# A change to a kernel

A Trainium2 kernel in raw Bass. Each change is traced through the code before it is run; then its result is given, and at the end why.

## The inputs

From the reference program:

~~~python
D_MODEL = 1024
BATCH = 1
SEQ = 2048
DEPTH = 1
DEC_BATCH = 8
DEC_SEQ = 8
PAST_LEN = 16384
PAGE_SIZE = 128
MIX_WIDTH = D_MODEL
POOL_WIDTH = MIX_WIDTH // 2
SSM_WIDTH = MIX_WIDTH - POOL_WIDTH
POOL_WINDOWS = (2, 4, 8, 16)
N_POOL_GROUPS = len(POOL_WINDOWS)
POOL_GROUP = POOL_WIDTH // N_POOL_GROUPS
POOL_BUF = max(POOL_WINDOWS) - 1
SSM_GROUP = 16
N_SSM_GROUPS = SSM_WIDTH // SSM_GROUP
SSM_STATE = 64
DT_MIN = 1e-3
DT_MAX = 1e-1
N_EXPERT_GROUPS = 4
EXPERTS_PER_GROUP = 4
N_EXPERTS = N_EXPERT_GROUPS * EXPERTS_PER_GROUP
EXPERT_TOP_K = 2
EXPERT_HIDDEN = 256
N_MOD = 6
EPS = 1e-6
kernel_name = 'hybrid_pool_s5_hmoe_adaln_step'
~~~

The reference program's inputs, by name, type and shape:

~~~text
x_prompt: float32 [1, 2048, 1024]
x_sample: float32 [8, 8, 1024]
c_prompt: float32 [1, 1024]
c_sample: float32 [8, 1024]
state_pool: float32 [1, 8, 15, 512]
state_ssm_re: float32 [1, 8, 32, 64]
state_ssm_im: float32 [1, 8, 32, 64]
w_ada: float32 [1, 1024, 6144]
b_ada: float32 [1, 6144]
norm1_g: float32 [1, 1024]
w_in: float32 [1, 1024, 1024]
pool_w: float32 [1, 4, 128, 128]
pool_scale: float32 [1, 512]
ssm_a_re: float32 [1, 32, 64]
ssm_a_im: float32 [1, 32, 64]
ssm_log_dt: float32 [1, 32]
ssm_b_re: float32 [1, 32, 64, 16]
ssm_b_im: float32 [1, 32, 64, 16]
ssm_c_re: float32 [1, 32, 16, 64]
ssm_c_im: float32 [1, 32, 16, 64]
ssm_d: float32 [1, 32, 16]
glu_w: float32 [1, 512, 512]
glu_b: float32 [1, 512]
w_out: float32 [1, 1024, 1024]
norm2_g: float32 [1, 1024]
router_w1: float32 [1, 1024, 4]
router_b1: float32 [1, 4]
router_w2: float32 [1, 4, 1024, 4]
router_b2: float32 [1, 4, 4]
exp_w_gate: float32 [1, 16, 1024, 256]
exp_w_up: float32 [1, 16, 1024, 256]
exp_w_down: float32 [1, 16, 256, 1024]
final_norm_g: float32 [1024]
~~~

## The kernel

This version passes the check below. Parts that the changes do not touch are left out, as marked.

~~~python
from contextlib import ExitStack
import numpy as np
import concourse.bass as bass
from concourse import mybir
F32 = mybir.dt.float32
F32R = mybir.dt.float32r
I32 = mybir.dt.int32
BF16 = mybir.dt.bfloat16
ALU = mybir.AluOpType
ACT = mybir.ActivationFunctionType
AX_X = mybir.AxisListType.X
P = 128
D = 1024
KD = D // P
HALF = D // 2
QH = HALF // P
TP = 2048
NSEQ = 8
LSEQ = 8
TS = NSEQ * LSEQ
TOK = TP + TS
ROWS = NSEQ + 1
BLK = 512
NBLK = TP // BLK
TPB = BLK // P
STEP = 8
NCH = TOK // STEP
PCH = TP // STEP
LOG_CH = PCH.bit_length() - 1
G = 32
GH = 16
NS = 64
PAIRS = G // 2
BUF = 15
# ... lines 35 to 46 left out
    def link(self, ins):
        self.n += 1
        ins.then_inc(self.sem, 1)
        self.eng.wait_ge(self.sem, self.base + self.n)
class Core:
# ... lines 52 to 56 left out
    def sb(self, stack, name, shape, dt=F32):
# ... lines 58 to 60 left out
        at, full = self.top, f"{self.stage}_{name}"
# ... lines 62 to 108 left out
CP = 2
# ... lines 110 to 113 left out
CW = ADA2_W // 4
def front(k, a, T, u_pool, u_d, mod_d, mix_d, vb_d, cl_d, kk_d):
# ... lines 116 to 118 left out
    with ExitStack() as st:
# ... lines 120 to 132 left out
        U = k.over("U", [P, G, NCH], "junk")
        VB = k.over("VB", [P, 2, PAIRS, P], "junk", skip=G * NCH * 4)
        T.U, T.VB, T.at, T.end = U, VB, k.where["junk"], k.where["junk"] + G * NCH * 4 + 2 * PAIRS * P * 4
        hf = k.sb(st, "hf", [P, 2, BLK])
        c_sb = k.over("c_sb", [ROWS, D], "hf")
        ust = k.sb(st, "ust", [P, 2, BLK])
# ... lines 139 to 141 left out
        brow = k.over("brow", [PAIRS, 2, 2 * GH * NS], "w_lo", skip=2 * G * NS * 4)
        t4 = k.sb(st, "t4", [P, 4, CP * (STEP + 1) * GH])
        WB = k.sb(st, "WB", [P, 2, CP, P])
        tst = k.sb(st, "tst", [P, 2, BLK])
        CL = k.sb(st, "CLst", [P, 2, CP, (STEP + 1) * GH])
        hs_hi = k.over("hs_hi", [P, KD, TS], "CLst", F32R)
        u_s = k.over("u_s", [TS, 2, HALF], "tst")
        zu = k.sb(st, "zu", [P, 2, BUF + BLK])
        x_smp = k.over("x_smp", [TS, D], "zu")
        zw = k.sb(st, "zw", [P, 2, BUF + BLK])
# ... lines 152 to 156 left out
        hs_lo = k.over("hs_lo", [P, KD, TS], "pst", F32R)
# ... lines 158 to 160 left out
        sfac = k.over("sfac", [P, 2, KD * NSEQ], "zw", skip=BLK * 4)
        ssx = k.sb(st, "ssx", [TS, 4])
        PWR = k.sb(st, "PWR", [P, 2, STEP, PAIRS])
        B = k.sb(st, "B", [P, 2, PAIRS, GH])
# ... lines 165 to 174 left out
        tail = k.sb(st, "tail", [P, QH, BUF])
# ... lines 176 to 181 left out
        psX = k.ps(st, "psX", [P, 2, BLK])
        psC = k.ps(st, "psC", [P, BLK])
        names = ("c_in", "tab_in", "c3_in", "b3_in", "d3_in", "pw_in", "small_in", "b2_in0", "b2_in1",
# ... lines 185 to 191 stand in the diff
        raw1_in = [k.sem(f"fr_raw1_in{i}") for i in range(4)]
        raw2_in = [k.sem(f"fr_raw2_in{i}") for i in range(2)]
        w_in = [k.sem(f"fr_w_in{i}") for i in range(2)]
        ust_out = [k.sem(f"fr_ust_out{i}") for i in range(2)]
        tst_out = [k.sem(f"fr_tst_out{i}") for i in range(2)]
        x_s = a["x_sample"].rearrange("b t d -> (b t) d")
        u_v = u_d.rearrange("(s h) g c -> s g h c", h=GH)
        GB, CB = P // GH, BLK // STEP
        NA = KD
        VB_AT = {1: 0, 5: 1}
        KK_AT = {4: 0, 7: 1}
# ... lines 203 to 209 stand in the diff
            return FILL0 + 2 * c + 1
        def t_steps(m):
            return (2 * (m - 3), 2 * (m - 3) + 1) if 3 <= m <= 6 else ()
        with nc.Block() as block:
            @block.sync
            def _(sp):
# ... lines 216 to 222 left out
                for i, n in enumerate(("ssm_c_re", "ssm_c_im")):
                    sp.dma_start(crow[:, i, :].rearrange("h (g p) -> h g p", g=G),
# ... lines 225 to 252 left out
                def ada_second(n):
                    j, t = divmod(n, KD)
                    c0 = 2 * D + j * ADA2_W
                    if n >= 2:
                        sp.wait_ge(s["ada2_mm"], n - 1)
                    sp.dma_start(raw2[:, n % 2, :], ada[t, :, c0:c0 + ADA2_W]).then_inc(raw2_in[n % 2], 16)
                def bias_second(j):
                    if j >= 2:
                        sp.wait_ge(s["a2_ev"], j - 1)
                    for c in range(4):
                        c0 = 2 * D + j * ADA2_W + c * CW
                        sp.dma_start(b2[CR * c:CR * c + CR, j % 2, :], a["b_ada"][:, c0:c0 + CW].broadcast_to([CR, CW])
                                     ).then_inc(s[f"b2_in{j % 2}"], 16)
                def mod_store(j):
                    sp.wait_ge(s["a2_ev"], j + 1)
                    for c in range(4):
                        c0 = 2 * D + j * ADA2_W + c * CW
                        sp.dma_start(mod_d[:, c0:c0 + CW], modrow[CR * c:CR * c + ROWS, j % 2, :]).then_inc(s[f"mod_out{j % 2}"], 16)
                def vb_store(c):
                    f = vb_fill(c)
                    sp.wait_ge(s["x_evac"], f + 1)
                    src = tst[:, f % 2, :].rearrange("p (i k n) -> p i k n", i=2, k=CP)
                    dst = vb_d if c < VB_KEEP else VB
                    sp.dma_start(dst[:, :, c * CP:(c + 1) * CP, :], src).then_inc(tst_out[f % 2], 16)
                def kk_store(c):
                    f = kk_fill(c)
                    sp.wait_ge(s["kk_add"], c + 1)
                    for i in range(4):
                        sp.dma_start(kk_d[:, 4 * c + i, :], tst[CR * i:CR * i + GH, f % 2, 0:P]).then_inc(tst_out[f % 2], 16)
                def cl_store(c):
                    sp.wait_ge(s["cl_ready"], c + 1)
                    sp.dma_start(cl_d[:, :, c * CP:(c + 1) * CP, :], CL[:]).then_inc(s["cl_out"], 16)
                def x_load(b):
# ... lines 286 to 302 stand in the diff
                    sp.dma_start(U[:, gs, NCH - CB:NCH], u_d[:, gs, NCH - CB:NCH]).then_inc(s["u_last"], 16)
# ... lines 304 to 310 stand in the diff
                    c1 = NSEQ + (NBLK - 1) * CB
                    sp.dma_start(U[:, :, 0:c1], u_d[:, :, 0:c1]).then_inc(s["u_last"], 16)
                    sp.wait_ge(tst_out[1], 16 * VB_KEEP)
                    sp.dma_start(VB[:, :, 0:VB_KEEP * CP, :], vb_d[:, :, 0:VB_KEEP * CP, :]).then_inc(s["vb_out"], 16)
# ... lines 315 to 319 left out
                for b in range(NBLK):
                    for m in range(KD):
                        sp.wait_ge(s["u_evac"], 8 * b + m + 1)
# ... lines 323 to 337 stand in the diff
                            mod_store(b - 1)
                            if b + 1 < ADA2_N:
                                bias_second(b + 1)
# ... lines 341 to 347 left out
                        if m == 7:
                            if b + 2 < NBLK:
# ... lines 350 to 352 left out
                sp.wait_ge(s["tail_ok"], 1 + QH * NBLK)
                sp.dma_start(u_pool[:, 0:BUF].rearrange("(q p) j -> p q j", p=P), tail[:]).then_inc(s["tail_out"], 16)
# ... lines 355 to 357 left out
                sp.wait_ge(s["p_out"], 16 * QH * NBLK)
                sp.wait_ge(s["cl_out"], 16 * NCK)
                for u in range(2):
# ... lines 361 to 367 stand in the diff
            def _(pool):
                ch = Chain(pool, s["pool_step"])
                pool.memset(k.ident[:], 0.0).then_inc(s["ident_ok"], 1)
# ... lines 371 to 378 left out
                for b in range(NBLK):
                    for q, w in enumerate(WINDOWS):
                        n = 4 * b + q
                        u = zu[:, q % 2]
                        pool.wait_ge(s["u_evac"], 8 * b + q + 1)
                        ch.link(pool.tensor_copy(u[:, 0:BUF], tail[:, q, :]))
                        pool.tensor_copy(tail[:, q, :], u[:, BLK:BLK + BUF]).then_inc(s["tail_ok"], 1)
                        if b == 0 and q == 0:
                            pool.wait_ge(s["mod_sb"], 1)
                        zc, lag, slot = u, 1, 0
                        while lag < w:
                            zn, b0 = zw[:, slot % 2], 2 * lag - 1
                            ch.link(pool.tensor_tensor(zn[:, b0:], zc[:, b0:], zc[:, b0 - lag:BUF + BLK - lag], ALU.add))
                            zc, lag, slot = zn, 2 * lag, slot + 1
                        h = BUF
                        if b == 0:
                            if q == 0:
                                pool.wait_ge(s["cnt_ok"], 1)
                            h = BUF + 16
                            pool.tensor_tensor(zc[:, BUF:h], zc[:, BUF:h], cnt[:, q, :], ALU.mult).then_inc(s["pool_step"], 1)
# ... lines 399 to 403 left out
                        pool.tensor_tensor(pooled[:], zc[:, BUF:], u[:, BUF:], ALU.subtract).then_inc(s["pooled_ok"], 1)
                        pool.wait_ge(s["pooled_ok"], n + 1)
            @block.tensor
            def _(pe):
# ... lines 408 to 414 left out
                def ada_second(n):
                    j, t = divmod(n, KD)
                    pe.wait_ge(raw2_in[n % 2], 16 * (n // 2 + 1))
                    if t == 0:
                        pe.wait_ge(s["mod_sb"], 1)
                        if j:
                            pe.wait_ge(s["a2_ev"], j)
# ... lines 422 to 424 left out
                    mm.then_inc(s["ada2_mm"], 1)
                def turn(b, t, rows, tiles):
# ... lines 427 to 430 left out
                    if b == 1 and t == 0:
                        pe.wait_ge(s["s_ev"], 2)
# ... lines 433 to 436 left out
                def product(b, m):
# ... lines 438 to 441 left out
                    if 8 * b + m >= 2:
                        pe.wait_ge(s["u_evac"], 8 * b + m - 1)
                    elif m == 0:
                        pe.wait_ge(s["hs_lo"], 1)
# ... lines 446 to 449 left out
                def sample_product(n):
# ... lines 451 to 454 left out
                    mm.then_inc(s["s_mm"], 1)
                def sample_turn():
                    pe.wait_ge(s["us_done"], 2)
# ... lines 458 to 460 left out
                    mm.then_inc(s["us_turn"], 1)
                def fill(f):
                    if f >= 2:
                        pe.wait_ge(s["x_evac"], f - 1)
                    return psX[:, f % 2, :]
                def vb_turn(c):
                    x = fill(vb_fill(c))
                    pe.wait_ge(s["wb_ready"], c + 1)
# ... lines 469 to 471 left out
                    mm.then_inc(s["x_fill"], 1)
                def kk_product(c):
# ... lines 474 to 481 left out
                    mm.then_inc(s["x_fill"], 1)
                def pooled_product(b, q):
                    n = 4 * b + q
                    if n == 0:
                        pe.wait_ge(s["pw_in"], 32)
                        pe.wait_ge(s["us_done"], 2)
# ... lines 488 to 502 left out
                mm.then_inc(s["x_fill"], 1)
                pe.wait_ge(s["c3_in"], 32)
                x = fill(1)
                for i in range(2):
                    for p in range(PAIRS):
                        c0 = (i * PAIRS + p) * GH
                        mm = pe.transpose(x[:, c0:c0 + GH], crow[:, i, p * P:(p + 1) * P], idt[0:GH, 0:GH])
                mm.then_inc(s["x_fill"], 1)
                pe.wait_ge(s["b3_in"], 32)
                x = fill(2)
                for i in range(2):
                    for h in range(GH):
                        c0 = (i * GH + h) * PAIRS
                        mm = pe.transpose(x[:, c0:c0 + PAIRS], brow[:, i, :].rearrange("k (q h) -> k h q", h=GH)[:, h],
                                          idt[0:PAIRS, 0:PAIRS])
                mm.then_inc(s["x_fill"], 1)
# ... lines 519 to 522 left out
                pe.wait_ge(s["xs_norm"], 1)
                for t in range(KD):
                    mm = pe.transpose(psM[:, 0, t * TS:(t + 1) * TS], x_smp[:, t * P:(t + 1) * P], idt[0:TS, 0:TS])
                mm.then_inc(s["xs_turn"], 1)
# ... lines 527 to 532 left out
                pe.wait_ge(s["hs_lo"], 1)
# ... lines 534 to 536 left out
                for b in range(NBLK):
                    for m in range(KD):
                        product(b, m)
                        ada_second(8 * b + m)
                        if b == 0 and m == 0:
                            pe.wait_ge(s["w_l"], 8)
                            pe.wait_ge(s["us_done"], 1)
# ... lines 544 to 552 left out
                        for t in t_steps(m):
                            if b + 1 < NBLK:
                                turn(b + 1, t, P, TPB)
            @block.scalar
            def _(act):
# ... lines 558 to 569 left out
                def modulate(b, t):
# ... lines 571 to 573 left out
                    if b == 1 and t == 0:
                        act.wait_ge(s["hs_lo"], 1)
                    act.activation(hf[:, t % 2, :], psT[:, t % 2, :], ACT.Identity, bias=B1[:, t, 0:1],
                                   scale=A1[:, t, 0:1]).then_inc(s["hf_done"], 1)
                def evac(b, m):
                    act.wait_ge(s["mm_done"], 8 * b + m + 1)
                    if m < QH:
                        if 4 * b + m >= 2:
                            act.wait_ge(s["pooled_ok"], 4 * b + m - 1)
# ... lines 583 to 593 stand in the diff
                        act.wait_ge(tst_out[f % 2], 16 * parts * ((f - FILL0) // 2))
                    act.copy(tst[:, f % 2, 0:w], psX[:, f % 2, 0:w]).then_inc(s["x_evac"], 1)
                def pooled_out(b, q):
# ... lines 597 to 607 left out
                act.wait_ge(s["x_fill"], 1)
                act.copy(sm[:, 0:3, :].rearrange("p a k -> p (a k)"), psX[:, 0, 0:3 * PAIRS]).then_inc(s["x_evac"], 1)
                act.wait_ge(s["x_fill"], 2)
                act.copy(C[:].rearrange("p a k h -> p (a k h)"), psX[:, 1, :]).then_inc(s["x_evac"], 1)
                act.wait_ge(s["x_fill"], 3)
                for i in range(2):
                    ins = act.copy(B[:, i].rearrange("p k h -> p h k"),
                                   psX[:, 0, i * GH * PAIRS:(i + 1) * GH * PAIRS].rearrange("p (h k) -> p h k", h=GH))
                ins.then_inc(s["x_evac"], 1)
# ... lines 617 to 628 left out
                for h in range(2):
                    act.wait_ge(w_in[h], 16)
                    for j in range(4):
                        act.copy(w_hi[:, 2 * j:2 * j + 2, h * BLK:(h + 1) * BLK], wraw[h][:, 2 * j:2 * j + 2, :]
                                 ).then_inc(s["w_h"], 1)
                act.wait_ge(s["s_mm"], 1)
                act.copy(u_s[:, 0, :], psC[0:TS, :]).then_inc(s["us_done"], 1)
                for b in range(NBLK):
                    for m in range(KD):
                        evac(b, m)
                        if b == 0 and m == 0:
                            act.wait_ge(s["s_mm"], 2)
                            act.copy(u_s[:, 1, :], psC[0:TS, :]).then_inc(s["us_done"], 1)
# ... lines 642 to 648 stand in the diff
                            if b + 1 < NBLK:
                                norm(b + 1, P, TPB)
                        if m - 1 in VB_AT:
# ... lines 652 to 656 left out
                        if b + 1 < NBLK:
# ... lines 658 to 661 left out
            def _(dve):
# ... lines 663 to 714 left out
                def more_powers():
# ... lines 716 to 722 left out
                    for j in range(STEP):
                        ins = dve.tensor_copy(PWR[:, :, STEP - 1 - j, :], PW[:, :, j, :])
# ... lines 725 to 738 left out
                def input_rows():
                    dve.wait_ge(s["x_evac"], 3)
# ... lines 741 to 749 left out
                def vb_chunk(c):
                    ks = slice(c * CP, (c + 1) * CP)
                    if c:
                        dve.wait_ge(s["x_fill"], vb_fill(c - 1) + 1)
# ... lines 754 to 760 left out
                    dve.sem_inc(s["wb_ready"], 1)
                def cl_chunk(c):
                    ks = slice(c * CP, (c + 1) * CP)
                    if c:
                        dve.wait_ge(s["x_fill"], kk_fill(c - 1) + 1)
                        dve.wait_ge(s["cl_out"], 16 * c)
                    else:
                        dve.wait_ge(s["x_evac"], 3)
# ... lines 769 to 787 left out
                def normalise(b, rows, tiles):
# ... lines 789 to 795 left out
                    for j in range(tiles):
                        ins = ts(xraw[0:rows, j, :], xraw[0:rows, j, :], ss[0:rows, 3 * TPB + j:3 * TPB + j + 1], None,
# ... lines 798 to 805 left out
                def sample_split():
                    for i, x in enumerate((A1, B1)):
                        ins = dve.tensor_copy(sfac[:, i, :].rearrange("p (k r) -> p k r", k=KD), x[:, :, 1:ROWS])
# ... lines 809 to 816 left out
                    tt(h, h, fac[1], ALU.add).then_inc(s["hs_step"], 1)
                    dve.wait_ge(s["hs_step"], 3)
                    dve.tensor_copy(hs_hi[:].rearrange("p k n -> p (k n)"), hf[:, 0, :]).then_inc(s["hs_step"], 1)
                    dve.wait_ge(s["hs_step"], 4)
                    tt(hs_lo[:].rearrange("p k n -> p (k n)"), hf[:, 0, :], hs_hi[:].rearrange("p k n -> p (k n)").bitcast(F32),
                       ALU.subtract).then_inc(s["hs_lo"], 1)
                def weights_lo(h):
                    if h == 0:
                        dve.wait_ge(s["x_fill"], 3)
# ... lines 826 to 830 left out
                def mod_row(j):
                    dve.wait_ge(s["ada2_mm"], KD * (j + 1))
# ... lines 833 to 835 left out
                    tt(modrow[:, j % 2, :], psA[:, 0:CW], b2[:, j % 2, :], ALU.add
                       ).then_inc(s["a2_ev"], 1)
# ... lines 838 to 844 left out
                dve.tensor_copy(arow[:, 2, :].rearrange("k (g p) -> k g p", g=2),
                                dtrow[:, 2:4].unsqueeze(2).broadcast_to([PAIRS, 2, NS])).then_inc(s["dt_row"], 1)
                dve.wait_ge(s["cnt_i_ok"], 1)
                ch.link(dve.tensor_copy(cnt[:, QH, :], cnt_i[:]))
                for q, w in enumerate(WINDOWS):
                    ins = ts(cnt[:, q, :], cnt[:, QH, :], float(w), None, ALU.min)
                ch.link(ins)
                dve.reciprocal(cnt[:, 0:QH, :], cnt[:, 0:QH, :]).then_inc(s["cnt_ok"], 1)
                dve.wait_ge(s["x_evac"], 1)
# ... lines 854 to 858 left out
                dve.reciprocal(ssx[:, 3:4], ssx[:, 2:3]).then_inc(s["xs_rstd"], 1)
                dve.wait_ge(s["xs_rstd"], 1)
                ts(x_smp[:], x_smp[:], ssx[:, 3:4], None, ALU.mult).then_inc(s["xs_norm"], 1)
# ... lines 862 to 898 left out
HC = PCH // 2
QP = 4
def mixers(k, a, o, T_, u_pool, u_d, mix_d, g_d, vb_d, cl_d, kk_d):
# ... lines 902 to 904 left out
    with ExitStack() as st:
        U, VB = T_.U, T_.VB
        H = k.sb(st, "H", [P, 2, PAIRS, NCH + 1])
        E = k.sb(st, "E", [P, 2, PAIRS, HC])
        T = k.sb(st, "T", [P, G, P])
        CL = k.sb(st, "CL", [P, 2, PAIRS, (STEP + 1) * GH])
        k.skip_to(st, T_.end)
        rt = k.sb(st, "rt", [P, 4, QP, HC])
        vt = k.sb(st, "vt", [P, 2, QP, HC + 1])
        gt = k.sb(st, "gt", [P, 2, QP, HC + 1])
        rho = k.sb(st, "rho", [P, PAIRS, HC + 1])
        zs = k.sb(st, "zs", [P, QH, NSEQ, ZS])
        ws = k.sb(st, "ws", [P, 2, NSEQ, ZS])
        pooled_s = k.sb(st, "pooled_s", [P, 2, TS])
        yst = k.sb(st, "yst", [P, 2, NCH])
# ... lines 920 to 922 left out
        h0 = k.sb(st, "h0", [P, 2, NSEQ, PAIRS])
        vs = k.sb(st, "vs", [P, 2, PAIRS, NSEQ])
        fin_s = k.sb(st, "fin_s", [P, 2, NSEQ, PAIRS])
        h0row = k.sb(st, "h0row", [P, 2, P])
        sprow = k.sb(st, "sprow", [NSEQ * BUF, HALF])
        nprow = k.sb(st, "nprow", [TS, 2, HALF])
        ztail = k.sb(st, "ztail", [P, QH, BUF])
        zsrow = k.sb(st, "zsrow", [P, QH, TS])
        finrow = k.sb(st, "finrow", [P, 4, P])
        psX = k.ps(st, "psX", [P, 4, BLK])
        psP = k.ps(st, "psP", [P, 2, BLK])
        names = ("h0_in", "sp_in", "pw_in", "cl_in", "zt_in", "x_fill", "x_evac", "t_zero",
                 "t_in", "dve_step", "pool_step", "pooled", "p_mm", "p_evac", "h_ready", "h_head", "np_out", "fin_out",
                 "fin_ok")
# ... lines 937 to 943 stand in the diff
            @block.sync
            def _(sp):
                sp.dma_start(sprow[:], a["state_pool"][0].rearrange("b j c -> (b j) c")).then_inc(s["sp_in"], 16)
# ... lines 947 to 949 left out
                sp.dma_start(zsrow[:], u_pool[:, BUF:BUF + TS].rearrange("(q p) j -> p q j", p=P)).then_inc(s["zt_in"], 16)
                sp.dma_start(ztail[:], u_pool[:, 0:BUF].rearrange("(q p) j -> p q j", p=P)).then_inc(s["zt_in"], 16)
# ... lines 952 to 954 left out
                for i in range(2):
                    sp.dma_start(CL[:, i], cl_d[:, i]).then_inc(s["cl_in"], 16)
                sp.wait_ge(s["t_zero"], 1)
                for i in range(STEP):
                    sp.dma_start(T[i * GH:(i + 1) * GH, :, i * GH:P], kk_d[:, :, 0:P - i * GH]).then_inc(s["t_in"], 16)
                sp.dma_start(o["pool_s"][0, :, 0:BUF - LSEQ, :], a["state_pool"][0, :, LSEQ:BUF, :]).then_inc(s["np_out"], 16)
                sp.wait_ge(s["np_out"], 48)
            @block.gpsimd
            def _(pool):
                ch = Chain(pool, s["pool_step"])
                pool.memset(T[:], 0.0).then_inc(s["t_zero"], 1)
                pool.wait_ge(s["zt_in"], 32)
                ch.link(pool.tensor_copy(zs[:, :, :, BUF:ZS].rearrange("p q b j -> p (q b) j"),
                                         zsrow[:].rearrange("p q (b j) -> p (q b) j", j=LSEQ)))
                pool.wait_ge(s["x_evac"], at["hist"] + 1)
                for q, w in enumerate(WINDOWS):
                    sc, lag, slot = zs[:, q], 1, 0
                    while lag < w:
                        sn, b0 = ws[:, slot % 2], 2 * lag - 1
                        ch.link(pool.tensor_tensor(sn[:, :, b0:ZS], sc[:, :, b0:ZS], sc[:, :, b0 - lag:ZS - lag], ALU.add))
                        sc, lag, slot = sn, 2 * lag, slot + 1
                    ch.link(pool.tensor_scalar(sc[:, :, BUF:ZS], sc[:, :, BUF:ZS], 1.0 / w, None, ALU.mult))
                    if q >= 2:
                        pool.wait_ge(s["p_mm"], q - 1)
                    pool.tensor_tensor(pooled_s[:, q % 2, :].rearrange("p (b j) -> p b j", b=NSEQ), sc[:, :, BUF:ZS],
                                       zs[:, q, :, BUF:ZS], ALU.subtract).then_inc(s["pooled"], 1)
                    pool.wait_ge(s["pooled"], q + 1)
            @block.tensor
            def _(pe):
                idt = k.ident
                def slot(n):
                    i = at[n]
                    if i >= 4:
                        pe.wait_ge(s["x_evac"], i - 3)
                    return psX[:, i % 4, :]
                def pooled_product(q):
                    if q == 0:
                        pe.wait_ge(s["pw_in"], 32)
                    pe.wait_ge(s["pooled"], q + 1)
                    if q >= 2:
# ... lines 995 to 1000 stand in the diff
                for q in range(QH):
                    mm = pe.transpose(x[:, q * nh:(q + 1) * nh], sprow[:, q * P:(q + 1) * P], idt[0:nh, 0:nh])
                mm.then_inc(s["x_fill"], 1)
                pe.wait_ge(s["h0_in"], 32)
                x = slot("h0")
                for i in range(2):
                    mm = pe.transpose(x[:, i * P:(i + 1) * P], h0row[:, i, :], idt[:])
                mm.then_inc(s["x_fill"], 1)
                pe.wait_ge(s["zt_in"], 32)
                x = slot("np_s")
                for q in range(QH):
                    mm = pe.transpose(x[0:TS, q * P:(q + 1) * P], zsrow[:, q, :], idt[:])
                mm.then_inc(s["x_fill"], 1)
                x = slot("np_p")
# ... lines 1015 to 1041 stand in the diff
                mm.then_inc(s["x_fill"], 1)
                pe.wait_ge(s["fin_ok"], 1)
                x = slot("fin_s")
                for i in range(2):
                    mm = pe.transpose(x[:, i * P:(i + 1) * P], fin_s[:, i].rearrange("p b k -> p (b k)"), idt[:])
                mm.then_inc(s["x_fill"], 1)
            @block.scalar
            def _(act):
                def evac(n, out, rows=P, w=BLK, func=None, f=None):
                    i = at[n]
                    act.wait_ge(s["x_fill"], i + 1)
                    x = psX[0:rows, i % 4, 0:w]
# ... lines 1054 to 1059 stand in the diff
                evac("np_s", nprow[:, 0, :], rows=TS)
                evac("np_p", nprow[0:BUF, 1, :], rows=BUF)
# ... lines 1062 to 1073 stand in the diff
                    if q >= 2:
                        act.wait_ge(p_out[q % 2], 16 * (q // 2))
                    act.activation(pst[:, q % 2, :], psP[:, q % 2, 0:TS], ACT.Copy, scale=pscale[:, q:q + 1]
                                   ).then_inc(s["p_evac"], 1)
                    act.wait_ge(s["p_evac"], q + 1)
                    act.dma_start(mix_d[q * P:(q + 1) * P, TP:TOK], pst[:, q % 2, :]).then_inc(p_out[q % 2], 16)
                for g in range(G):
                    if g >= 2:
                        act.wait_ge(y_out[g % 2], 16 * (g // 2))
                    evac(f"Y{g}", yst[:, g % 2, :], w=NCH, func=ACT.Gelu_apprx_tanh)
                    act.wait_ge(s["x_evac"], at[f"Y{g}"] + 1)
# ... lines 1085 to 1088 left out
                act.wait_ge(s["x_evac"], at["fin_s"] + 1)
# ... lines 1090 to 1095 left out
                for u in range(2):
                    act.wait_ge(y_out[u], 16 * (G // 2))
                    act.wait_ge(p_out[u], 32)
            @block.vector
            def _(dve):
# ... lines 1101 to 1111 left out
                for j in range(LOG_CH - 1):
# ... lines 1113 to 1115 left out
                    for c0 in range(0, m, 32):
                        w = min(m, 32)
                        bc = [ph[:, 2 + j, i, :].unsqueeze(2).broadcast_to([P, PAIRS, w]) for i in range(2)]
                        cmul(E[:, 0, :, m + c0:m + c0 + w], E[:, 1, :, m + c0:m + c0 + w], E[:, 0, :, c0:c0 + w],
# ... lines 1120 to 1135 stand in the diff
                        er, ei = [E[:, i, ks, :] for i in range(2)]
                        t = [rt[:, j] for j in range(4)]
                        tt(t[0], hr, er, ALU.mult)
# ... lines 1139 to 1141 left out
                        dve.tensor_copy(vt[:, :, :, 0], H[:, :, ks, c0 - 1])
                        tt(vt[:, 0, :, 1:], t[0], t[1], ALU.add)
                        ch.link(tt(vt[:, 1, :, 1:], t[2], t[3], ALU.subtract))
                        for i in range(2):
                            ins = dve.tensor_tensor_scan(gt[:, i].rearrange("p k c -> p (k c)"),
                                                         rho[:, ks, :].rearrange("p k c -> p (k c)"),
                                                         vt[:, i].rearrange("p k c -> p (k c)"), 0.0, ALU.mult, ALU.add)
                        ch.link(ins)
                        gr, gi = [gt[:, i, :, 1:] for i in range(2)]
                        tt(t[0], gr, er, ALU.mult)
                        tt(t[1], gi, ei, ALU.mult)
                        tt(t[2], gr, ei, ALU.mult)
# ... lines 1154 to 1160 stand in the diff
                fin_t = rtf[:, 4 * P:6 * P].rearrange("p (a b k) -> p a b k", a=2, b=NSEQ)
                cmul(fin_t[:, 0], fin_t[:, 1], h0[:, 0], h0[:, 1], p8[0], p8[1], t4)
                for i in range(2):
                    ins = tt(fin_s[:, i], fin_t[:, i], vs[:, i].rearrange("p k b -> p b k"), ALU.add)
                ins.then_inc(s["fin_ok"], 1)
def glu(k, a, g_d, mix_d, wo_hi, wo_lo):
    nc = k.nc
    k.stage = "glu"
    CB = BLK // STEP
    with ExitStack() as st:
# ... lines 1171 to 1188 left out
        with nc.Block() as block:
            def g_load(sp, b, u, w):
                c0 = b * CB + NSEQ if w == BLK else 0
                for q in range(QH):
                    sp.dma_start(gf[:, u, q, 0:w].rearrange("p (s c) -> p s c", s=STEP),
                                 g_d[q * P:(q + 1) * P, :, bass.ds(c0, w // STEP)]).then_inc(g_in[u], 16)
            @block.sync
            def _(sp):
# ... lines 1197 to 1201 left out
                for b in range(3, NBLK + 1):
                    sp.wait_ge(mo_done, 4 * (b - 2))
                    g_load(sp, b, b % 3, BLK if b < NBLK else TS)
                for u in range(2):
                    sp.wait_ge(mo_out[u], 16 * 2 * (NBLK + 1))
# ... lines 1207 to 1221 left out
            def _(act):
                act.wait_ge(gw_in, 16)
                act.copy(gw_hi[:], gw[:]).then_inc(gw_h, 1)
                def split_hi(b):
# ... lines 1226 to 1229 left out
                    act.copy(g_hi[:, u, :, 0:w], gf[:, b % 3, :, 0:w]).then_inc(ghi, 1)
                split_hi(0)
                act.wait_ge(gb_in, 16)
                for b in range(NBLK + 1):
                    u, w = b % 2, BLK if b < NBLK else TS
                    for m in range(QH):
                        if m == 1 and b < NBLK:
                            split_hi(b + 1)
                        if m == 3 and b < WP:
                            act.wait_ge(wraw_in[b % 2], 16 * (b // 2 + 1))
                            act.copy(wo_hi[:, :, b * BLK // 2:(b + 1) * BLK // 2], wraw[:, b % 2]).then_inc(wo_h, 1)
# ... lines 1241 to 1292 left out
def out_projection(k, a, mod_d, mix_d, acc_d, x2s_d, h2_d, wo_hi, wo_lo, lg):
# ... lines 1294 to 1296 left out
    with ExitStack() as st:
# ... lines 1298 to 1327 left out
        with nc.Block() as block:
            @block.sync
            def _(sp):
                def load_mix(t, u):
                    c0 = t * P if isinstance(t, int) else sp.snap(t * P)
                    sp.dma_start(mixf[:, u], mixv[:, :, bass.ds(c0, P)]).then_inc(m_in[u], 16)
                def load_x(t, u):
                    c0 = t * P if isinstance(t, int) else sp.snap(t * P)
                    sp.dma_start(xt[:, u, :], a["x_prompt"][0, bass.ds(c0, P), :]).then_inc(xt_in[u], 16)
                def store(t, u, rows):
                    c0 = t * P if isinstance(t, int) else sp.snap(t * P)
# ... lines 1339 to 1760 left out
def experts(k, a, h2_d, acc_d, mod_d, R, W):
    nc = k.nc
    k.stage = "experts"
    with ExitStack() as st:
# ... lines 1765 to 1774 left out
        g2 = k.sb(st, "g2", [P, D])
# ... lines 1776 to 1778 left out
        psX = k.ps(st, "psX", [P, D])
# ... lines 1780 to 2005 left out
def final_norm(k, a, o, acc_d, x2s_d, mod_d):
# ... lines 2007 to 2009 left out
    with ExitStack() as st:
# ... lines 2011 to 2013 left out
        g2 = k.sb(st, "g2", [TS, D])
# ... lines 2015 to 2073 left out
        self.to = k.sb(st, "to", [P, NCOL], I32)
# ... lines 2075 to 2078 left out
def hybrid_step(nc, a, o):
    with ExitStack() as s0:
        k = Core(nc, s0)
        k.ident = k.sb(s0, "ident", [P, P])
        u_pool = k.dram("u_pool", [HALF, BUF + TS])
# ... lines 2084 to 2093 left out
        with ExitStack() as st:
            T = Tables(k, st)
# ... lines 2096 to 2126 left out
~~~

## The check

Each version is built for the chip and then run in the instruction-level simulator with its race detector on. The run must end, and the outputs must be finite and agree with the reference within bounds. A version can fail by a data race, a semaphore race, a deadlock, NaN or inf, wrong values, a read of memory that it has not written, or a refusal by the build. The simulator fills memory that was never written with NaN and refuses most reads of bytes that still belong to an earlier tile.

## Change 1, to the kernel above

~~~diff
--- before.py
+++ after.py
@@ -185,7 +185,7 @@
                  "ident_ok", "ct_zero", "silu_done", "ct_ps", "ct_sb", "dt_row", "arg", "sins", "ada_mm", "mod_sb",
                  "modt_ps", "modt_sb", "w_h", "w_l", "x_in", "sq", "ms", "rt", "rstd", "xn_done", "t_done", "hf_done",
                  "hi_done", "lo_done", "mm_done", "u_evac", "xs_in", "xs_sq", "xs_ms", "xs_rt",
-                 "xs_rstd", "xs_norm", "xs_turn", "hs_f", "hs_step", "hs_lo", "s_mm", "us_done", "us_turn", "s_ev", "s_out", "ada2_mm", "a2_ev", "mod_out0", "mod_out1", "wb_ready",
+                 "xs_rstd", "xs_norm", "xs_turn", "hs_f", "hs_step", "hs_lo", "s_mm", "us_done", "us_turn", "s_ev", "s_out", "st_out", "ada2_mm", "a2_ev", "mod_out0", "mod_out1", "wb_ready",
                  "cl_ready", "cl_out", "x_fill", "x_evac", "kk_add", "cnt_i_ok", "cnt_ok", "tail_ok", "pool_step",
                  "pooled_ok", "vb_out", "u_last", "p_mm", "p_evac", "p_out", "tail_out", "dve_step")
         s = {n: k.sem("fr_" + n) for n in names}
@@ -203,7 +203,8 @@
         POOL_AT = {2: 0, 3: 1, 4: 2, 6: 3}
         FILL0 = 3
         VB_KEEP = CHUNKS_PER_BLOCK * (NBLK - 1)
-        S_OUT = 16 * (1 + QH * STEP)
+        S_OUT = 16 * QH * STEP
+        S_AT, S_PART = (3, 8, 9, 10, 11, 16, 17, 18), 4
         def vb_fill(c):
             return FILL0 + 2 * c
         def kk_fill(c):
@@ -286,17 +287,17 @@
                     sp.wait_ge(s["t_done"], 8 * b)
                     sp.dma_start(xraw[:], a["x_prompt"][0, b * BLK:(b + 1) * BLK, :]
                                  .rearrange("(j p) d -> p j d", p=P)).then_inc(s["x_in"], 16)
-                def sample_store(m):
-                    sp.wait_ge(s["s_ev"], m + 1)
-                    if m == 0:
-                        sp.dma_start(u_pool[:, BUF:BUF + TS].rearrange("(m p) n -> p m n", p=P),
-                                     ust[:, 0, 0:QH * TS].rearrange("p (m n) -> p m n", m=QH)).then_inc(s["s_out"], 16)
-                    else:
-                        for q in range(QH):
-                            for i in range(STEP):
-                                c0 = q * TS + i * NSEQ
-                                sp.dma_start(u_v[i, q * GB:(q + 1) * GB, :, 0:NSEQ], ust[:, 1, c0:c0 + NSEQ]
-                                             ).then_inc(s["s_out"], 16)
+                def sample_rows():
+                    sp.wait_ge(s["s_ev"], 1)
+                    sp.dma_start(u_pool[:, BUF:BUF + TS].rearrange("(m p) n -> p m n", p=P),
+                                 ust[:, 0, 0:QH * TS].rearrange("p (m n) -> p m n", m=QH)).then_inc(s["s_out"], 16)
+                def sample_steps(n):
+                    sp.wait_ge(s["s_ev"], 2)
+                    for j in range(n * S_PART, min((n + 1) * S_PART, QH * STEP)):
+                        q, i = divmod(j, STEP)
+                        c0 = P + q * TS + i * NSEQ
+                        sp.dma_start(u_v[i, q * GB:(q + 1) * GB, :, 0:NSEQ], tst[:, 0, c0:c0 + NSEQ]
+                                     ).then_inc(s["st_out"], 16)
                 def last_load(m):
                     gs = slice((m - QH) * GB, (m - QH + 1) * GB)
                     sp.wait_ge(ust_out[m % 2], 16 * STEP * (2 * (NBLK - 1) + (m - QH) // 2 + 1))
@@ -304,7 +305,7 @@
                 def fetch():
                     for u in range(2):
                         sp.wait_ge(ust_out[u], 16 * STEP * 2 * (NBLK - 1))
-                    sp.wait_ge(s["s_out"], S_OUT)
+                    sp.wait_ge(s["st_out"], S_OUT)
                     sp.wait_ge(s["mm_done"], 8 * (NBLK - 1))
                     sp.wait_ge(s["t_done"], 8 * NBLK)
                     sp.wait_ge(s["xn_done"], NBLK)
@@ -323,15 +324,17 @@
                         if m >= QH:
                             c0 = NSEQ + b * (BLK // STEP)
                             gs = slice((m - QH) * GB, (m - QH + 1) * GB)
-                            for i in range(STEP):
+                            for i in range(STEP if b + 1 < NBLK else STEP // 2):
                                 sp.dma_start(u_v[i, gs, :, c0:c0 + CB],
                                              ust[:, m % 2, i * CB:(i + 1) * CB]).then_inc(ust_out[m % 2], 16)
-                            if b + 1 == NBLK and m > QH:
-                                last_load(m - 1)
+                            if b + 1 == NBLK:
+                                last_load(m)
                         if 8 * b + m + 2 < 8 * NBLK:
                             ada_second(8 * b + m + 2)
-                        if b == 0 and m in (2, 3):
-                            sample_store(m - 2)
+                        if b == 0 and m == 2:
+                            sample_rows()
+                        if 8 * b + m in S_AT:
+                            sample_steps(S_AT.index(8 * b + m))
                         if m == 0 and b + 1 == NBLK:
                             fetch()
                         if m == 0 and b >= 1:
@@ -361,7 +364,6 @@
                     sp.wait_ge(s[f"mod_out{u}"], 64 * (ADA2_N // 2))
                 for u in range(2):
                     sp.wait_ge(tst_out[u], (64, 16)[u] * NCK)
-                last_load(KD - 1)
                 sp.wait_ge(s["u_last"], 16 * (1 + QH))
                 sp.wait_ge(s["vb_out"], 16)
             @block.gpsimd
@@ -583,11 +585,17 @@
                         act.copy(zu[:, m % 2, BUF:], psM[:, m % 2, :]).then_inc(s["u_evac"], 1)
                     else:
                         if b == 0 and m == QH:
-                            act.wait_ge(s["s_out"], S_OUT)
+                            act.wait_ge(s["s_out"], 16)
                         if 2 * b + (m - QH) // 2:
                             act.wait_ge(ust_out[m % 2], 16 * STEP * (2 * b + (m - QH) // 2))
                         act.copy(ust[:, m % 2, :].rearrange("p (s c) -> p c s", s=STEP),
                                  psM[:, m % 2, :].rearrange("p (c s) -> p c s", s=STEP)).then_inc(s["u_evac"], 1)
+                        if b + 1 == NBLK:
+                            act.wait_ge(s["u_evac"], 8 * b + m + 1)
+                            c0, gs = NSEQ + b * CB, slice((m - QH) * GB, (m - QH + 1) * GB)
+                            for i in range(STEP // 2, STEP):
+                                act.dma_start(u_v[i, gs, :, c0:c0 + CB],
+                                              ust[:, m % 2, i * CB:(i + 1) * CB]).then_inc(ust_out[m % 2], 16)
                 def table(f, w, parts):
                     act.wait_ge(s["x_fill"], f + 1)
                     if f >= FILL0 + 2:
@@ -642,7 +650,7 @@
                         if b == 0 and m == 1:
                             act.wait_ge(s["us_turn"], 1)
                             act.copy(ust[:, 0, 0:QH * TS], psT[:, 0, 0:QH * TS]).then_inc(s["s_ev"], 1)
-                            act.copy(ust[:, 1, 0:QH * TS].rearrange("p (m s c) -> p m s c", m=QH, s=STEP),
+                            act.copy(tst[:, 0, P:P + QH * TS].rearrange("p (m s c) -> p m s c", m=QH, s=STEP),
                                      psT[:, 0, QH * TS:2 * QH * TS].rearrange("p (m c s) -> p m s c", m=QH, s=STEP)
                                      ).then_inc(s["s_ev"], 1)
                         if m == 1:
@@ -937,7 +945,7 @@
         s = {n: k.sem("m_" + n) for n in names}
         y_out = [k.sem(f"m_y_out{i}") for i in range(2)]
         p_out = [k.sem(f"m_p_out{i}") for i in range(2)]
-        order = ["hist", "h0", "np_s", "np_p"] + [f"V{i}" for i in range(2 * PAIRS)] + \
+        order = [f"V{i}" for i in range(2 * PAIRS)] + ["hist", "h0", "np_s", "np_p"] + \
             [f"Y{i}" for i in range(G)] + ["fin_p", "fin_s"]
         at = {n: i for i, n in enumerate(order)}
         with nc.Block() as block:
@@ -995,6 +1003,13 @@
                         pe.wait_ge(s["p_evac"], q - 1)
                     pe.matmul(psP[:, q % 2, 0:TS], pw[:, q, :], pooled_s[:, q % 2, :], start=True, stop=True
                               ).then_inc(s["p_mm"], 1)
+                for p in range(PAIRS):
+                    for i in range(2):
+                        x = slot(f"V{2 * p + i}")
+                        for g2 in range(2):
+                            mm = pe.matmul(x[NS * g2:NS * g2 + NS, 0:NCH], VB[:, i, p, NS * g2:NS * g2 + NS],
+                                           U[:, 2 * p + g2, :], start=True, stop=True)
+                        mm.then_inc(s["x_fill"], 1)
                 pe.wait_ge(s["sp_in"], 16)
                 x = slot("hist")
                 nh = NSEQ * BUF
@@ -1015,27 +1030,23 @@
                 for q in range(QH):
                     mm = pe.transpose(x[0:BUF, q * P:(q + 1) * P], ztail[:, q, :], idt[:])
                 mm.then_inc(s["x_fill"], 1)
-                for p in range(PAIRS):
-                    for i in range(2):
-                        x = slot(f"V{2 * p + i}")
-                        for g2 in range(2):
-                            mm = pe.matmul(x[NS * g2:NS * g2 + NS, 0:NCH], VB[:, i, p, NS * g2:NS * g2 + NS],
-                                           U[:, 2 * p + g2, :], start=True, stop=True)
-                        mm.then_inc(s["x_fill"], 1)
                 for q in range(QH):
                     pooled_product(q)
                 pe.wait_ge(s["t_in"], 16 * STEP)
                 pe.wait_ge(s["cl_in"], 32)
-                pe.wait_ge(s["h_head"], 1)
-                for g in range(G):
-                    p, g2 = divmod(g, 2)
-                    pe.wait_ge(s["h_ready"], PAIRS // QP + p // QP + 1)
-                    x = slot(f"Y{g}")[:, 0:NCH]
-                    r = slice(NS * g2, NS * g2 + NS)
-                    pe.matmul(x, T[:, g, :], U[:, g, :], start=True, stop=False)
+                for p in range(PAIRS):
+                    x = [slot(f"Y{2 * p + g2}")[:, 0:NCH] for g2 in range(2)]
+                    for g2 in range(2):
+                        pe.matmul(x[g2], T[:, 2 * p + g2, :], U[:, 2 * p + g2, :], start=True, stop=False)
+                    if p == 0:
+                        pe.wait_ge(s["h_head"], 1)
+                    pe.wait_ge(s["h_ready"], p // QP + 1)
                     for i in range(2):
-                        mm = pe.matmul(x, CL[r, i, p, GH:], H[r, i, p, 0:NCH], start=False, stop=i == 1)
-                    mm.then_inc(s["x_fill"], 1)
+                        for g2 in range(2):
+                            r = slice(NS * g2, NS * g2 + NS)
+                            mm = pe.matmul(x[g2], CL[r, i, p, GH:], H[r, i, p, 0:NCH], start=False, stop=i == 1)
+                            if i == 1:
+                                mm.then_inc(s["x_fill"], 1)
                 x = slot("fin_p")
                 for i in range(2):
                     mm = pe.transpose(x[0:PAIRS, i * P:(i + 1) * P], H[:, i, :, NCH], idt[:])
@@ -1054,6 +1065,12 @@
                     if f:
                         x = f(x)
                     (act.activation(out, x, func) if func else act.copy(out, x)).then_inc(s["x_evac"], 1)
+                for p in range(PAIRS):
+                    for i in range(2):
+                        n = at[f"V{2 * p + i}"]
+                        act.wait_ge(s["x_fill"], n + 1)
+                        act.copy(vs[:, i, p, :], psX[:, n % 4, 0:NSEQ])
+                        act.copy(H[:, i, p, NSEQ + 1:NCH + 1], psX[:, n % 4, NSEQ:NCH]).then_inc(s["x_evac"], 1)
                 evac("hist", zs[:, :, :, 0:BUF],
                      w=QH * NSEQ * BUF, f=lambda x: x.rearrange("p (q b j) -> p q b j", q=QH, b=NSEQ))
                 evac("h0", h0[:].rearrange("p a b k -> p (a b k)"), w=2 * P)
@@ -1062,12 +1079,6 @@
                 act.wait_ge(s["x_evac"], at["np_p"] + 1)
                 act.dma_start(o["pool_s"][0, :, BUF - LSEQ:BUF, :], nprow[:, 0, :]).then_inc(s["np_out"], 16)
                 act.dma_start(o["pool_p"][0, 0], nprow[0:BUF, 1, :]).then_inc(s["np_out"], 16)
-                for p in range(PAIRS):
-                    for i in range(2):
-                        n = at[f"V{2 * p + i}"]
-                        act.wait_ge(s["x_fill"], n + 1)
-                        act.copy(vs[:, i, p, :], psX[:, n % 4, 0:NSEQ])
-                        act.copy(H[:, i, p, NSEQ + 1:NCH + 1], psX[:, n % 4, NSEQ:NCH]).then_inc(s["x_evac"], 1)
                 act.wait_ge(s["pw_in"], 32)
                 for q in range(QH):
                     act.wait_ge(s["p_mm"], q + 1)
@@ -1120,16 +1131,13 @@
                              E[:, 1, :, c0:c0 + w], bc[0], bc[1], t4)
                 dve.tensor_copy(rho[:, :, 1:], sm[:, 6, :].unsqueeze(2).broadcast_to([P, PAIRS, HC]))
                 ch.link(dve.memset(rho[:, :, 0:1], 0.0))
-                dve.wait_ge(s["x_evac"], at["h0"] + 1)
                 for i in range(2):
-                    dve.tensor_copy(H[:, i, :, 0:NSEQ].rearrange("p k b -> p b k"), h0[:, i])
                     ins = dve.memset(H[:, i, :, NSEQ:NSEQ + 1], 0.0)
-                ins.then_inc(s["h_head"], 1)
-                dve.wait_ge(s["h_head"], 1)
-                for half in range(2):
-                    c0 = NSEQ + 1 + half * HC
-                    for q in range(PAIRS // QP):
-                        ks = slice(q * QP, (q + 1) * QP)
+                ch.link(ins)
+                for q in range(PAIRS // QP):
+                    ks = slice(q * QP, (q + 1) * QP)
+                    for half in range(2):
+                        c0 = NSEQ + 1 + half * HC
                         if half == 0:
                             dve.wait_ge(s["x_evac"], at[f"V{2 * QP * (q + 1) - 1}"] + 1)
                         hr, hi = [H[:, i, ks, c0:c0 + HC] for i in range(2)]
@@ -1154,7 +1162,12 @@
                         ch.link(tt(t[3], gi, er, ALU.mult))
                         tt(hr, t[0], t[1], ALU.subtract)
                         ch.link(tt(hi, t[2], t[3], ALU.add))
-                        dve.sem_inc(s["h_ready"], 1)
+                    if q == 0:
+                        dve.wait_ge(s["x_evac"], at["h0"] + 1)
+                        for i in range(2):
+                            ins = dve.tensor_copy(H[:, i, :, 0:NSEQ].rearrange("p k b -> p b k"), h0[:, i])
+                        ins.then_inc(s["h_head"], 1)
+                    dve.sem_inc(s["h_ready"], 1)
                 p8 = [PW[:, i, STEP:STEP + 1, :].broadcast_to([P, NSEQ, PAIRS]) for i in range(2)]
                 rtf = rt[:].rearrange("p j k c -> p (j k c)")
                 t4 = [rtf[:, j * P:(j + 1) * P].rearrange("p (b k) -> p b k", b=NSEQ) for j in range(4)]
~~~

### Trace

1. Hunks in order.
 - Front names: adds semaphore `st_out`.
 - Constants: `S_OUT` becomes 16·4·8 = 512; `S_AT` has eight places and `S_PART` is 4.
 - SP: `sample_store` splits into `sample_rows` (ust slot 0, `s_out`) and `sample_steps` (tst slot 0 from column P, `st_out`).
 - `fetch`: waits `st_out`.
 - SP loop: last block issues only steps 0..3; `last_load(m)` moves up; the tail `last_load(KD - 1)` goes.
 - ACT `evac`: waits `s_out` 16; issues steps 4..7 in the last block.
 - ACT sample copy: goes to tst instead of ust slot 1.
 - Mixers `order`: V0..V31 are now 0..31, hist 32, h0 33, np_s 34, np_p 35, Y0..Y31 36..67, fin 68 and 69.
 - PE: V block moved first; Y loop in pairs over two psX banks.
 - ACT: V evacuation moved first.
 - DVE: q outer, half inner; h0 copy moved after q = 0; `h_ready` counts 4.

2. tst slot 0: does the sample copy overwrite `u_s`, which lies over tst? `u_s` is [64, 2, 512], the full 4096 bytes per partition. ACT does `act.wait_ge(s["us_turn"], 1)` before the copy, and `us_turn` is on the last transpose. The Trainium skill's TensorE page has matmuls finish in program order, so all reads of `u_s` are over. ACT's second `us_done` copy precedes the turn through `us_done` 2.

3. Can a table fill overwrite columns 128..383 of slot 0 before the stores end in block 2? `vb_fill(c)` = 3 + 2c is odd, so slot 1. `kk_fill(c)` = 4 + 2c is even, so slot 0, written by `tst[:, f % 2, 0:w]`. The call that gives w for kk is left out; `kk_store` reads only `0:P`. Fills 0..2 go to `sm`, `C`, `B`. With w = P, the new bytes start exactly at the end. The first vb table (m − 1 = 1, so m = 2) follows the sample copy on ACT.

4. Do the reads match the written bytes? The write is `tst[:, 0, P:P + QH * TS]`, columns 128..383. For j = 0, c0 = 128; for j = 13 (q 1, i 5), c0 = 128 + 64 + 40 = 232; for j = 31, c0 = 128 + 192 + 56 = 376, ending at 384. Eight places times four give 32 DMAs, 512 increments. The last place, 18, is block 2, m = 2; `fetch` is at block 3, m = 0, and its 512 equals the whole total. `sample_steps` waits `s_ev` 2, which ACT raises at block 0, m = 1, before place 3.

5. ust slot 0: `u_pool`'s store is guarded by `s_out` 16 before ACT's block 0, m = 4 write. Slot 1 no longer holds sample data, so m = 5 needs no guard. Completion of `s_out` is seen by ACT.

6. `ust_out` now counts from two queues. Before block 3 each parity has 6·128 = 768. For m = 4, SP adds 64 and ACT adds 64, making 896. `last_load(4)` waits 128·(6 + 0 + 1) = 896; ACT at m = 6 waits 128·7 = 896; `last_load(6)` waits 1024. Can ACT's early increments satisfy `fetch`'s 768? ACT's evac at m = 4 itself waits 768 before it issues, so those extra counts come after that total. Neither slot can reach a threshold with a DMA missing.

7. Deadlock between SP and ACT? SP at (3, 4) issues four stores and then blocks for ACT's four. ACT issues them directly after its evac, behind only `u_evac` 8b + m + 1, its own increment. SP has already issued its half before blocking, so ACT's m = 6 wait is met. No cycle.

8. Is U's tail overwritten onto live junk earlier? `last_load(4)` at m = 4 still follows `fetch`'s waits on the same SP queue, including `t_done` 32 and `xn_done` 4, and `fetch` writes the surrounding columns of the same groups. Columns are 200..263 in both store and load. `u_last` totals 16·(1 + 4), as waited. The removed tail load is issued at m = 7.

9. Mixers slots. PE, ACT and `order` all run V, hist, h0, np_s, np_p, then Y. V4 waits `x_evac` 1; Y0 (36, bank 0) waits 33, which is hist's evacuation; Y1 waits 34; Y31 (67) waits 64. The paired slots ask only for evacuations up to two back from the pair, never for one another.

10. Interleaved accumulation: the skill's PSUM page says that `first_mm` clears its own bank × quadrants. The two groups stand in different 2 KiB banks, so neither start clears the other. Row tile 0..63 writes only x[0], row tile 64..127 only x[1], so different CL row tiles do not share a bank. `x_fill` rises on i = 1, g2 = 0 then 1, in Y order.

11. DVE, q = 0, half 0: waits `x_evac` at["V7"] + 1 = 8; q = 3 waits 32. `vt[..., 0]` reads H column 8, whose memsets are linked by `ch.link(ins)`; this replaces the removed `h_head` wait. Half 1 reads column 8 + HC, written just before. Is `hr` complete? It precedes the linked `hi` write, and VectorE is strict FIFO; the link waits for the later one. The `t`, `vt` and `gt` reuse sits behind the same link.

12. Who writes H columns 0..7 before PE reads them? DVE after q = 0, behind `x_evac` 34 (h0); PE waits `h_head` 1 at p = 0. It also waits `h_ready` p // 4 + 1, raised after both halves, so p = 15 waits 4 of 4. ACT reaches h0 without needing DVE: V and hist depend on PE, which depends on `x_evac` and `sp_in` alone. Later scan writes touch other pairs than those PE reads. The final `fin_s` uses h0 behind 34 and vs behind 32; `fin_p` follows the last `h_ready`.

13. Pool's hist wait uses at["hist"] + 1 = 33, and the pooled chain keeps its `p_mm` and `p_evac` waits. All inputs of the V matmuls, U and VB, were awaited by `u_last`, `vb_out` and `tst_out` in the front.

14. Weighing: nothing printed fails. The riskiest new access is the sample parking in tst slot 0 across two blocks; `kk_store`'s `0:P` range and fill parity support it, though kk's w is unseen. The moved h0 copy is closed by `h_head`. The forecast is a pass.

Verdict before the run: it passes the check (chance of passing: 87 in 100).

### Result

The version passed the check.

## Why change 1 passed

A near version failed with a semaphore race:

~~~text
SemaphoreRace: Activation (I-2420) waits for semaphore $149 fr_s_out >= 16, which can be met by SP (I-174) (incremented it to 16) and also by SP (I-182) (incremented it to 80): on hardware the wait may pass after either.
~~~

From that version to this one:

~~~diff
--- before.py
+++ after.py
@@ -186,5 +186,5 @@
                  "modt_ps", "modt_sb", "w_h", "w_l", "x_in", "sq", "ms", "rt", "rstd", "xn_done", "t_done", "hf_done",
                  "hi_done", "lo_done", "mm_done", "u_evac", "xs_in", "xs_sq", "xs_ms", "xs_rt",
-                 "xs_rstd", "xs_norm", "xs_turn", "hs_f", "hs_step", "hs_lo", "s_mm", "us_done", "us_turn", "s_ev", "s_out", "ada2_mm", "a2_ev", "mod_out0", "mod_out1", "wb_ready",
+                 "xs_rstd", "xs_norm", "xs_turn", "hs_f", "hs_step", "hs_lo", "s_mm", "us_done", "us_turn", "s_ev", "s_out", "st_out", "ada2_mm", "a2_ev", "mod_out0", "mod_out1", "wb_ready",
                  "cl_ready", "cl_out", "x_fill", "x_evac", "kk_add", "cnt_i_ok", "cnt_ok", "tail_ok", "pool_step",
                  "pooled_ok", "vb_out", "u_last", "p_mm", "p_evac", "p_out", "tail_out", "dve_step")
@@ -204,5 +204,5 @@
         FILL0 = 3
         VB_KEEP = CHUNKS_PER_BLOCK * (NBLK - 1)
-        S_OUT = 16 * (1 + QH * STEP)
+        S_OUT = 16 * QH * STEP
         S_AT, S_PART = (3, 8, 9, 10, 11, 16, 17, 18), 4
         def vb_fill(c):
@@ -298,5 +298,5 @@
                         c0 = P + q * TS + i * NSEQ
                         sp.dma_start(u_v[i, q * GB:(q + 1) * GB, :, 0:NSEQ], tst[:, 0, c0:c0 + NSEQ]
-                                     ).then_inc(s["s_out"], 16)
+                                     ).then_inc(s["st_out"], 16)
                 def last_load(m):
                     gs = slice((m - QH) * GB, (m - QH + 1) * GB)
@@ -306,5 +306,5 @@
                     for u in range(2):
                         sp.wait_ge(ust_out[u], 16 * STEP * 2 * (NBLK - 1))
-                    sp.wait_ge(s["s_out"], S_OUT)
+                    sp.wait_ge(s["st_out"], S_OUT)
                     sp.wait_ge(s["mm_done"], 8 * (NBLK - 1))
                     sp.wait_ge(s["t_done"], 8 * NBLK)
~~~

The easiest place to break was the wait that lets ACT overwrite ust slot 0: `act.wait_ge(s["s_out"], 16)` at block 0, m = 4. It must mean that the one `u_pool` store from `ust[:, 0, 0:QH * TS]` has finished. In this version `sample_rows` alone increments `s_out`, by 16, while the 32 stores of `sample_steps` increment `st_out`. So 16 is the whole total of `s_out`, and `fetch` waits 512, the whole total of `st_out`.

In the near version all 33 stores shared `s_out`. SP issues the first four step stores at place 3, with no wait for the row store. The message says the ACT wait for 16 can be met by I-174, which took the semaphore to 16, and also by I-182, which took it to 80. I-174 is likely the row store and I-182 likely the fourth step store, as 16 + 4·16 = 80.

The deciding rule is the message's, that one wait may be met by different increments. The Trainium skill's DMA page gives the reason: each engine posts its own +1, so two DMAs in flight on one semaphore can fill a count before the first has landed. On a chip the near version could overwrite rows still being read (not run). The old wait for 528 was a whole total, so it had no such fault.

The trace in hindsight. The forecast was right. Step 5 decided it, guarding ust slot 0 "by `s_out` 16", and step 4 supplied the other half: 512 is the whole total of `st_out`. Neither said outright that `s_out` now has a single source, which is what the near version lacked, and step 14 ranked the parking in tst as the riskiest access instead.



Step 3 rested on the left-out width w of the kk table. Step 11 rested in part on left-out scan lines. The pass settles, for the simulator only, that the parked columns 128 to 383 survive and that the split `ust_out` counts, the reordered slots and the moved h0 copy carry no race it detects.

To carry over. When a change replaces a wait for a semaphore's full total by a wait for a smaller count, check that each increment of that semaphore which the wait does not count is ordered after the wait or after the increments that it counts; if one is ordered after neither, as here, give the guarded store its own semaphore.
